# A change to a kernel

A Trainium2 kernel in Tile for eight cores. Each change is traced through the code before it is run; then its result is given, and at the end why.

## The inputs

From the reference program:

~~~python
D_MODEL = 1024
BATCH = 1
SEQ = 512
DEPTH = 2
GRID_W = 64
CTX_LEN = 256
HEAD_DIM = 64
NORM_EPS = 1e-6
NA_HEADS = 8
NA_WIN_ROWS = 8
NA_WIN_COLS = 16
NA_W = NA_HEADS * HEAD_DIM
SW_HEADS = 8
SW_KV_HEADS = 2
SW_WINDOW = 128
SW_BLOCK = 128
SW_QW = SW_HEADS * HEAD_DIM
SW_KVW = SW_KV_HEADS * HEAD_DIM
ROPE_THETA = 10000.0
ROPE_FREQS = HEAD_DIM // 4
CONV_WIDTH = 512
CONV_K = 3
D_FF = -(-8 * D_MODEL // (3 * 256)) * 256
N_BRANCHES = 3
IN_SPLITS = (NA_W, NA_W, NA_W, SW_QW, SW_KVW, SW_KVW, CONV_WIDTH, CONV_WIDTH, CONV_WIDTH, N_BRANCHES * D_MODEL)
N_IN = sum(IN_SPLITS)
kernel_name = "hybrid_dit_natten_swa_shortconv"
_drawn_inputs = setup_float32
def setup_float32(seed: int = 0) -> dict:
    key = jax.random.key(0)
    ks = jax.random.split(key, 20)
    f32 = jnp.float32
    def nrm(k, shape, scale):
        return jax.random.normal(k, shape, f32) * scale
    return {
        "x": nrm(ks[0], (BATCH, SEQ, D_MODEL), 1.0),
        "c": nrm(ks[1], (BATCH, D_MODEL), 1.0),
        "ctx": nrm(ks[2], (BATCH, CTX_LEN, D_MODEL), 1.0),
        "c_ctx": nrm(ks[3], (D_MODEL,), 1.0),
        "w_ada": nrm(ks[4], (DEPTH, D_MODEL, 6 * D_MODEL), 0.5 * D_MODEL ** -0.5),
        "b_ada": nrm(ks[5], (DEPTH, 6 * D_MODEL), 0.02),
        "norm1_g": 1.0 + nrm(ks[6], (DEPTH, D_MODEL), 0.02),
        "norm2_g": 1.0 + nrm(ks[7], (DEPTH, D_MODEL), 0.02),
        "w_in": nrm(ks[8], (DEPTH, D_MODEL, N_IN), D_MODEL ** -0.5),
        "b_gate": nrm(ks[9], (DEPTH, N_BRANCHES * D_MODEL), 0.02),
        "na_rpb": nrm(ks[10], (DEPTH, NA_HEADS, 2 * NA_WIN_ROWS - 1, 2 * NA_WIN_COLS - 1), 0.1),
        "sw_sink": nrm(ks[11], (DEPTH, SW_HEADS), 1.0),
        "conv_w": nrm(ks[12], (DEPTH, CONV_K, CONV_WIDTH), CONV_K ** -0.5),
        "w_br_a": nrm(ks[13], (DEPTH, NA_W, D_MODEL), NA_W ** -0.5),
        "w_br_b": nrm(ks[14], (DEPTH, SW_QW, D_MODEL), SW_QW ** -0.5),
        "w_br_c": nrm(ks[15], (DEPTH, CONV_WIDTH, D_MODEL), CONV_WIDTH ** -0.5),
        "w_o": nrm(ks[16], (DEPTH, D_MODEL, D_MODEL), D_MODEL ** -0.5),
        "w_ffn_up": nrm(ks[17], (DEPTH, D_MODEL, 2 * D_FF), D_MODEL ** -0.5),
        "w_ffn_down": nrm(ks[18], (DEPTH, D_FF, D_MODEL), D_FF ** -0.5),
        "final_norm_g": 1.0 + nrm(ks[19], (D_MODEL,), 0.02),
    }
def setup_float32(seed=0):
    import zlib
    import numpy as np
    out = dict(_drawn_inputs(seed))
    spreads = {}
    factors = {'norm1_g': 5.477,
     'norm2_g': 26.578,
     'b_gate': 8.0,
     'na_rpb': 64.0,
     'sw_sink': 8.0,
     'final_norm_g': 7.929}
    for name, (base, spread) in spreads.items():
        noise = np.random.default_rng([zlib.crc32(name.encode()), seed]).standard_normal(out[name].shape)
        drawn = base * np.exp(spread * noise) if base else spread * noise
        out[name] = __import__('jax').numpy.asarray(drawn.astype(out[name].dtype))
    for name, factor in factors.items():
        out[name] = (out[name] * factor).astype(out[name].dtype)
    return out
def setup_inputs():
    return {k: jnp.asarray(v).astype(jnp.bfloat16) for k, v in setup_float32(0).items()}
~~~

## The kernel

This version passes the check below. Parts that the changes do not touch are left out, as marked.

~~~python
from concourse import mybir
import concourse.bass as bass
import numpy as np
import ml_dtypes
ALU = mybir.AluOpType
ACTF = mybir.ActivationFunctionType
AXL = mybir.AxisListType
BF = mybir.dt.bfloat16
F32 = mybir.dt.float32
AX = ("core_a", "core_b", "hbm")
NEG = -1.0e30
def input_shard_spec():
    return {
        "na_rpb": (None, AX, None, None),
        "sw_sink": (None, AX),
        "conv_w": (None, None, AX),
    }
def _constants():
    ident = np.eye(128, dtype=np.float32)
    perm = np.zeros((128, 128), np.float32)
    for d in range(32):
        perm[64 + 32 + d, 64 + d] = -1.0
# ... lines 23 to 31 left out
        for g2 in range(2):
# ... lines 33 to 57 left out
def kernel(tc, ins, outs):
# ... lines 59 to 63 left out
    scr = nc.dram_tensor("rpb_pad", [2, 512], BF)
    toe = nc.dram_tensor("rpb_toe", [6, 16, 15, 32], BF)
    toe2 = nc.dram_tensor("rpb_rows", [6, 16, 8, 256], BF)
    from contextlib import ExitStack
    with ExitStack() as es:
# ... lines 69 to 75 left out
        def ps1(dt=F32):
            return pp.tile([128, 512] if dt == F32 else [128, 1024], dt, name="pb1", tag="pb1")
        def ps2():
            return pp2.tile([128, 1024], F32, name="pb2", tag="pb2")
        SYNC = mybir.DependencyInfo(mybir.DependencyClass.Sync, mybir.DependencyReason.DATA)
        def hold(dma, on):
            if on is not None:
                tc.add_manual_dep(dma.ins, on.ins.name, SYNC, reason="keep the DMA queues free for an exchange")
        flow = []
        def bulk(dma, on=None):
            hold(dma, on)
            if len(flow) >= 3:
                hold(dma, flow[-3])
            flow.append(dma)
        pid = nc.sync.partition_id()
        sy, ac = nc.sync, nc.scalar
        ksm = cp.tile([128, 384], BF, name="ksm")
        prc = cp.tile([16, 128], BF, name="prc")
        prm1 = cp.tile([128, 128], BF, name="prm1")
        prm2 = cp.tile([20, 128], BF, name="prm2")
        xall = wp.tile([128, 6, 1024], BF, name="xall", tag="wab")
        xin = [xall[:, i, :] for i in range(6)]
        epst = cp.tile([128, 1], F32, name="epst")
# ... lines 99 to 104 left out
        W = [dict(), dict()]
        def load_ada(l, part, on=None):
            wa = ins["w_ada"][l].rearrange("(k p) n -> p k n", p=128)
            if part == 0:
                t = wp.tile([128, 8, 256], BF, name="wadaA", tag="wadaA")
                bulk(sy.dma_start(out=t[:], in_=wa[:, :, 0:2048][:, :, bass.ds(pid * 256, 256)]), on)
            else:
                t = wp.tile([128, 8, 512], BF, name="wadaB", tag="wadaB")
                bulk(sy.dma_start(out=t[:], in_=wa[:, :, 2048:6144][:, :, bass.ds(pid * 512, 512)]), on)
            W[l]["ada%d" % part] = t
        def load_qkv(l, on=None):
            w = ins["w_in"][l].rearrange("(k p) n -> p k n", p=128)
            t = wp.tile([128, 8, 9, 64], BF, name="wqkv", tag="wqkv")
            def seg(i, lo, hi, off):
                (bulk if l else hold)(sy.dma_start(out=t[:, :, i, :], in_=w[:, :, lo:hi][:, :, bass.ds(off, 64)]), on)
            seg(0, 0, 512, pid * 64)
# ... lines 121 to 129 left out
        def load_gate(l, on=None):
            w = ins["w_in"][l].rearrange("(k p) n -> p k n", p=128)
            t = wp.tile([128, 8, 3, 128], BF, name="wgate", tag="wgate")
            for j in range(3):
                bulk(sy.dma_start(out=t[:, :, j, :], in_=w[:, :, 3840 + 1024 * j:4864 + 1024 * j][:, :, bass.ds(pid * 128, 128)]), on)
            W[l]["gate"] = t
        def load_br(l, on=None):
            u = wp.tile([128, 8, 512], BF, name="wc", tag="wc")
            wc = ins["w_br_c"][l].rearrange("(r p) n -> p r n", p=64)
            bulk(sy.dma_start(out=u[0:64], in_=wc[:, :, 0:512]), on)
            bulk(sy.dma_start(out=u[64:128], in_=wc[:, :, 512:1024]), on)
            t = wp.tile([128, 8, 1024], BF, name="wab", tag="wab")
            wa = ins["w_br_a"][l].rearrange("(r p) n -> p r n", p=64)
            wb = ins["w_br_b"][l].rearrange("(r p) n -> p r n", p=64)
            for i in range(2):
                bulk(sy.dma_start(out=t[0:64, 4 * i:4 * i + 4], in_=wa[:, 4 * i:4 * i + 4]), on)
                bulk(sy.dma_start(out=t[64:128, 4 * i:4 * i + 4], in_=wb[:, 4 * i:4 * i + 4]), on)
            W[l]["ab"], W[l]["c"] = t, u
        def load_wo(l, on=None):
            t = wp.tile([128, 8, 1024], BF, name="wo", tag="wo")
            wv = ins["w_o"][l].rearrange("(k p) n -> p k n", p=128)
            for i in range(4):
                bulk(sy.dma_start(out=t[:, 2 * i:2 * i + 2], in_=wv[:, 2 * i:2 * i + 2]), on)
            W[l]["o"] = t
        def load_up(l, on=None):
            t = wp.tile([128, 8, 2, 352], BF, name="wup", tag="wup")
            wv = ins["w_ffn_up"][l].rearrange("(k p) n -> p k n", p=128)
            for i in range(2):
                bulk(sy.dma_start(out=t[:, :, i, :], in_=wv[:, :, 2816 * i:2816 * (i + 1)][:, :, bass.ds(pid * 352, 352)]), on)
            W[l]["up"] = t
        def load_down(l, on=None):
            t = wp.tile([128, 3, 1024], BF, name="wdn", tag="wdn")
            for j in range(3):
                n = 128 if j < 2 else 96
                bulk(sy.dma_start(out=t[0:n, j, :], in_=ins["w_ffn_down"][l][bass.ds(pid * 352 + 128 * j, n), :]), on)
            W[l]["down"] = t
# ... lines 166 to 174 left out
        ones = cp.tile([128, 128], BF, name="ones")
        nc.vector.memset(ones[:], 1.0)
        prT = cp.tile([128, 164], F32, name="prT")
        PF, PBG, PCV, PC = 128, 136, 142, 148
# ... lines 179 to 181 left out
        dummy = cp.tile([1, 1], F32, name="dummy")
        def table(f):
            nc.scalar.activation(dummy[:], epst[0:1, 0:1], f)
        table(ACTF.Exp)
        cth = cp.tile([128, 16], F32, name="cth")
        nc.scalar.activation(cth[:], prT[:, PC:PC + 16], ACTF.Tanh, scale=0.5)
        csf = cp.tile([128, 16], F32, name="csf")
        nc.vector.scalar_tensor_tensor(out=csf[:], in0=cth[:], scalar=1.0, in1=prT[:, PC:PC + 16], op0=ALU.add, op1=ALU.mult)
        csb = cp.tile([128, 8, 2], BF, name="csb")
        nc.vector.tensor_scalar(out=csb[:].rearrange("p k v -> p v k"), in0=csf[:].rearrange("p (v k) -> p v k", v=2),
                                scalar1=0.5, scalar2=None, op0=ALU.mult)
        KNA = cp.tile([128, 768], BF, name="KNA")
        KSW = cp.tile([128, 768], BF, name="KSW")
        U = cp.tile([128, 772], BF, name="U")
        QSW = cp.tile([128, 768], BF, name="QSW")
# ... lines 197 to 202 left out
        def stream(nm, v, T):
            s = Stream()
            s.nm, s.v, s.T, s.N, s.c0, s.u0 = nm, v, T, 8 * T, (0, 512)[v], (1, 515)[v]
            s.H = cp.tile([128, 8, 8, T], BF, name="H" + nm)
            s.G = cp.tile([128, 8, 3, T], BF, name="G" + nm)
            s.C = cp.tile([128, 8, T], BF, name="C" + nm)
            s.AB = cp.tile([128, 8, T], BF, name="AB" + nm)
            s.np, s.mp = (4, 2) if v == 0 else (2, 4)
            s.DR = [cp.tile([128, 8, s.mp, T], BF, name="DR%s%d" % (nm, j)) for j in range(s.np)]
            s.xT = cp.tile([128, 8, T], F32, name="xT" + nm)
            s.H0 = s.H[:].rearrange("p r k t -> p (r k t)").rearrange("p (k n) -> p k n", k=8)
            return s
        X, C = stream("x", 0, 64), stream("c", 1, 32)
        X.pieces, C.pieces = ((0, 2), (2, 3), (5, 3)), ((0, 8),)
        def half(i):
            s = Stream()
            s.nm, s.v, s.T, s.N, s.np, s.mp, s.pieces = "cx"[i], 0, 32, 256, 2, 4, X.pieces
            sl = slice(32 * i, 32 * i + 32)
            s.H, s.xT = X.H[:, :, :, sl], X.xT[:, :, sl]
            s.DR = [X.DR[2 * i + j][:].rearrange("p r m t -> p (r m t)").rearrange("p (r m t) -> p r m t", r=8, m=4) for j in range(2)]
            return s
        HALF = [half(0), half(1)]
        mat = [cp.tile([128, 8, 4], F32, name="ma%d" % l) for l in range(2)]
        mbt = [cp.tile([128, 8, 8], F32, name="mb%d" % l) for l in range(2)]
# ... lines 227 to 230 left out
        def xchg(dst, src, **kw):
            sm = cc.sems[semi[0]]
            semi[0] += 1
            inc = cc.remote_dma_broadcast_einops(dst, src, remote_sem=sm, **kw)
            cc.wait_inc(sm, inc, acquire=[dst])
        MOD = [dict(), dict()]
        K = {}
        def bc(ap, n, t):
            return ap.to_broadcast([128, n, t])
        def ada_mm(l, part):
            nb = 2 if part == 0 else 4
            w = W[l]["ada%d" % part]
            ps = ps1()
            for mm in range(nb):
                for k in range(8):
                    nc.tensor.matmul(ps[:, 2 * mm:2 * mm + 2], lhsT=w[:, k, 128 * mm:128 * mm + 128], rhs=csb[:, k, :],
                                     start=(k == 0), stop=(k == 7))
            t = sp.tile([128, 2 * nb], F32, name="mods_s%d%d" % (l, part), bufs=1)
            nc.vector.tensor_copy(out=t[:], in_=ps[:, 0:2 * nb])
            xchg((mat if part == 0 else mbt)[l][:], t[:], repeat="R p f -> S p R f")
        def ada_fin(l, part):
            d = (mat if part == 0 else mbt)[l][:]
            n = 16 if part == 0 else 32
            md = cp.tile([128, n, 2], F32, name="mod%d_%d" % (l, part))
# ... lines 255 to 258 left out
            def scale(sc, goff, name):
                t = cp.tile([128, 8, 2], F32, name=name)
                nc.vector.scalar_tensor_tensor(out=t[:], in0=sc, scalar=1.0,
                                               in1=prT[:, goff:goff + 8].unsqueeze(2).to_broadcast([128, 8, 2]),
                                               op0=ALU.add, op1=ALU.mult)
                return t
# ... lines 265 to 271 left out
        ss0 = cp.tile([128, 6], F32, name="ss0")
        sd0 = cp.tile([128, 6], F32, name="sd0")
        rs0 = cp.tile([128, 6], F32, name="rs0")
        dg0 = cp.tile([128, 6, 128], BF, name="dg0")
        wps = ps1()
        def heat0(n):
            for _ in range(n):
                nc.tensor.matmul(wps[:, 0:384], lhsT=ident, rhs=ksm[:], start=True, stop=True)
        def sq(i):
            if i in (1, 3):
                j1 = tp.tile([128, 1024], BF, name="junk", tag="t1", bufs=1)
                nc.vector.scalar_tensor_tensor(out=j1[:], in0=xin[i], scalar=1.0, in1=xin[i], op0=ALU.mult, op1=ALU.mult,
                                               accum_out=ss0[:, i:i + 1])
            else:
                j2 = tp.tile([128, 1024], BF, name="junk2", tag="t2", bufs=1)
                nc.scalar.activation(j2[:], xin[i], ACTF.Square, accum_out=ss0[:, i:i + 1])
        def rs_diag(a, b):
            nc.scalar.activation(sd0[:, a:b], ss0[:, a:b], ACTF.Sqrt, scale=1.0 / 1024, bias=epst[:])
            nc.vector.reciprocal(rs0[:, a:b], sd0[:, a:b])
            for q in range(a, b):
                nc.vector.tensor_scalar(out=dg0[:, q, :], in0=ident, scalar1=rs0[:, q:q + 1], scalar2=None, op0=ALU.mult)
        heat0(8)
        table(ACTF.Sqrt)
        sq(0)
        ada_mm(0, 0)
# ... lines 297 to 301 left out
        sq(5)
        t_ps = ps1(BF)
        nc.tensor.transpose(t_ps[:, 0:128], prm1[:, :], ident)
        nc.vector.tensor_copy(out=prT[:, 0:128], in_=t_ps[:, 0:128])
        ada_fin(0, 0)
        def late_loads():
            scr_ap, toe_ap = scr[:, :], toe[:, :, :, :]
            offs = (0, -8, -16)
            xown = tp.tile([96, 1024], BF, name="xown", tag="xown", bufs=1)
            kbg = cp.tile([128, 768 + 256 + 1024], BF, name="kbg")
            zt = cp.tile([2, 512], BF, name="zt")
            sinkb = cp.tile([128, 2], BF, name="sinkb")
# ... lines 314 to 323 left out
            t = wp.tile([128, 8, 3, 128], BF, name="wgate", tag="wgate")
            W[0]["gate"] = t
            w = ins["w_in"][0].rearrange("(k p) n -> p k n", p=128)
            def gl(j):
                sy.dma_start(out=t[:, :, j, :], in_=w[:, :, 3840 + 1024 * j:4864 + 1024 * j][:, :, bass.ds(pid * 128, 128)])
# ... lines 329 to 331 left out
            def toe1(l):
                for i in range(3):
                    sy.dma_start(out=toe[3 * l + i].rearrange("i a j -> a i j"),
                                 in_=bass.AP(tensor=scr_ap.tensor, offset=l * 512 + 16 + 15 + offs[i], ap=[[31, 15], [-1, 16], [1, 32]]))
            def toe_2(l):
                for i in range(3):
                    idx = 3 * l + i
                    sy.dma_start(out=toe2[idx], in_=bass.AP(tensor=toe_ap.tensor, offset=idx * 7680 + 7 * 32, ap=[[480, 16], [-32, 8], [1, 256]]))
            def raw_(l):
                rr = []
                for i in range(3):
                    raw = tp.tile([128, 8, 32], BF, name="rpbraw%d%d" % (l, i), tag="rpbraw%d%d" % (l, i), bufs=1)
                    sy.dma_start(out=raw[:].rearrange("p k j -> p (k j)"), in_=toe2[3 * l + i].rearrange("c r j -> (c r) j"))
                    rr.append(raw)
                K["rr%d" % l] = rr
            toe1(0)
# ... lines 348 to 360 left out
            K["mna"] = [kbg[:, 256 * i:256 * i + 256] for i in range(3)]
            K["mprev"], K["mnext"], K["sink"] = kbg[:, 768:896], kbg[:, 896:1024], sinkb
            K["c"], K["s"] = kbg[:, 1024:1536], kbg[:, 1536:2048]
        def nab_make(l):
            row = []
            for i in range(3):
                bt = cp.tile([128, 256], BF, name="nab%d" % i, tag="nab%d" % i)
                nc.gpsimd.tensor_tensor(
                    out=bt[:].rearrange("p (g c k) -> p g k c", g=4, k=8),
                    in0=K["rr%d" % l][i][:].rearrange("p k (g c) -> p g k c", g=4),
                    in1=K["mna"][i].rearrange("p (g c k) -> p g k c", g=4, k=8), op=ALU.add)
                row.append(bt)
            K["nab%d" % l] = row
        hbg = cp.tile([128, 6], F32, name="hbg")
        convd = cp.tile([128, 6, 128], BF, name="convd")
        def warm(n, rhs):
            p = ps1()
            w = rhs.shape[-1]
            for _ in range(n):
                nc.tensor.matmul(p[:, 0:w], lhsT=ident, rhs=rhs, start=True, stop=True)
        def add_gated(s, acc, a, n, gate):
            if n != 4 or s.T != 64:
                sl = slice(a, a + n)
                t = tp.tile([128, 8, s.T], F32, name="rt", tag="rt" + s.nm, bufs=1)
                nc.vector.tensor_tensor(out=t[:, sl], in0=acc[:, 0:n * s.T].rearrange("p (m t) -> p m t", m=n),
                                        in1=bc(gate[:, sl, s.v:s.v + 1], n, s.T), op=ALU.mult)
                nc.vector.tensor_tensor(out=s.xT[:, sl], in0=s.xT[:, sl], in1=t[:, sl], op=ALU.add)
                return
            for k in range(n):
                nc.vector.scalar_tensor_tensor(out=s.xT[:, a + k, :], in0=acc[:, k * s.T:k * s.T + s.T], scalar=gate[:, a + k, s.v:s.v + 1],
                                               in1=s.xT[:, a + k, :], op0=ALU.mult, op1=ALU.add)
        def resid(s, st, acc, a, n, gate, sc):
            T, sl = s.T, slice(a, a + n)
            if a == 0:
                st["xs"] = tp.tile([128, 8, T], BF, name="xsq", tag="xsq" + s.nm, bufs=1)
                st["xn"] = tp.tile([128, 8, T], F32, name="xn", tag="xn" + s.nm, bufs=1)
            add_gated(s, acc, a, n, gate)
            nc.scalar.activation(st["xs"][:, sl], s.xT[:, sl], ACTF.Square)
            if a + n == 8:
                for b in range(0, 8, n):
                    sl = slice(b, b + n)
                    nc.vector.tensor_tensor(out=st["xn"][:, sl], in0=s.xT[:, sl], in1=bc(sc[:, sl], n, T), op=ALU.mult)
        def stat_mm(s, st, a, n):
            if a == 0:
                st["ss"] = ps1()
            for k in range(a, a + n):
                nc.tensor.matmul(st["ss"][:, 0:s.T], lhsT=ones[:], rhs=st["xs"][:, k, :], start=(k == 0), stop=(k == 7))
        def rstd(s, st, exp=True):
            T = s.T
            sd = sp.tile([128, T], F32, name="sd", tag="sd" + s.nm, bufs=1)
            nc.scalar.activation(sd[:], st["ss"][:, 0:T], ACTF.Sqrt, scale=1.0 / 1024, bias=epst[:])
            if exp:
                table(ACTF.Exp)
            rs = sp.tile([128, T], F32, name="rs", tag="rs" + s.nm, bufs=1)
            nc.vector.reciprocal(rs[:], sd[:])
            return rs
        def norm_mod(s, st, sh, keep=0, exp=True):
            T = s.T
            rs = rstd(s, st, exp)
            h = tp.tile([128, 8, T], BF, name="hs", tag="hs" + s.nm, bufs=1)
            for a, n in s.pieces:
                sl = slice(a, a + n)
                nc.vector.tensor_tensor(out=st["xn"][:, sl], in0=st["xn"][:, sl], in1=rs[:].unsqueeze(1).to_broadcast([128, n, T]), op=ALU.mult)
                nc.vector.tensor_tensor(out=h[:, sl], in0=st["xn"][:, sl], in1=bc(sh[:, sl, s.v:s.v + 1], n, T), op=ALU.add)
                xchg(s.H[:, :, sl, :], h[:, sl, :], repeat="R p k t -> S p R k t")
                if keep:
                    warm(keep, h[:, sl, :].rearrange("p k t -> p (k t)"))
        def attend(units, fillers, spread):
            live = [dict() for _ in units]
            def stage0(i):
                live[i]["S"] = ps2()
                units[i]["qk"](live[i]["S"])
            def stage1(i):
                u, d = units[i], live[i]
                n = u["n"]
                negm = sp.tile([128, 1], F32, name="negm", tag="negm")
                nc.vector.reduce_max(negm[:], d["S"][:, 0:n], axis=AXL.X, negate=True)
                d["P"] = tp.tile([128, 641], BF, name="P", tag="P")
                d["rsum"] = sp.tile([128, 1], F32, name="rsum", tag="rsum")
                nc.scalar.activation(d["P"][:, 0:n], d["S"][:, 0:n], ACTF.Exp, bias=negm[:], accum_out=d["rsum"][:])
            def stage1c(i):
                u, d = units[i], live[i]
                nk = len(u["v"])
                rinv = sp.tile([128, 1], F32, name="rinv", tag="rinv")
                nc.vector.reciprocal(rinv[:], d["rsum"][:])
                nc.vector.tensor_scalar(out=d["P"][:, 0:128 * nk], in0=d["P"][:, 0:128 * nk], scalar1=rinv[:], scalar2=None, op0=ALU.mult)
            def stage2(i):
                u, d = units[i], live[i]
                nk = len(u["v"])
                d["pt"] = ps1(BF)
                for j in range(nk):
                    nc.tensor.transpose(d["pt"][:, 128 * j:128 * j + 128], d["P"][:, 128 * j:128 * j + 128], ident)
            def stage2c(i):
                u, d = units[i], live[i]
                nk = len(u["v"])
                pt = d["pt"]
                d["PT"] = tp.tile([128, 640], BF, name="PT", tag="PT")
                if u["sw"]:
                    nc.scalar.copy(d["PT"][:, 0:nk * 128], pt[:, 0:nk * 128])
                else:
                    nc.vector.tensor_copy(out=d["PT"][:, 0:nk * 128], in_=pt[:, 0:nk * 128])
            def stage3(i):
                u, d = units[i], live[i]
                d["o"] = o = ps1()
                nk = len(u["v"])
                for j, vc in enumerate(u["v"]):
                    nc.tensor.matmul(o[:, 0:128], lhsT=vc, rhs=d["PT"][:, 128 * j:128 * j + 128], start=(j == 0), stop=(j == nk - 1))
            n = len(units)
            fl = list(fillers)
            stage0(0)
            for t in range(n + 2):
# ... lines 472 to 477 left out
                if 0 <= t - 2 < n:
                    stage2c(t - 2)
                for _ in range(-(-(t + 1) * len(fillers) // spread) + (-t * len(fillers) // spread) if t < spread else 0):
                    fl.pop(0)()
                if 0 <= t - 1 < n:
# ... lines 483 to 490 left out
        def layer(l):
            L = Layer()
            L.m, L.l = MOD[l], l
            L.buf = {}
            return L
        def rhs(L, s, k, H=None):
            if L.l == 0 and H is None:
                return s.H0[:, k, :]
            return s.H[:, :, k, :]
        def proj(L, s, w_ap):
            p = ps1()
            for k in range(8):
                L.last = nc.tensor.matmul(p[:, 0:s.N], lhsT=w_ap(k), rhs=rhs(L, s, k), start=(k == 0), stop=(k == 7))
            return p
        def to_gm(dst):
            return dst.rearrange("p (g c r) -> p r g c", g=8, r=8)
        def from_nat(src):
            return src.rearrange("p (r g c) -> p r g c", g=8, r=8)
        def tiles_qkv(L):
            L.QNA = tp.tile([128, 768], BF, name="QNA", tag="QNA", bufs=1)
            L.VTN = tp.tile([128, 768], BF, name="VTN", tag="VTN", bufs=1)
            L.VTS = tp.tile([128, 512], BF, name="VTS", tag="VTS", bufs=1)
            L.V = tp.tile([128, 13, 128], BF, name="V", tag="V", bufs=1)
            L.rawq = tp.tile([128, 512], BF, name="raw", tag="raw")
            L.rawk = tp.tile([128, 512], BF, name="raw", tag="raw")
        def ev_q(L, p):
            nc.scalar.mul(L.rawq[:], p, 0.125)
            nc.scalar.mul(to_gm(L.QNA[:, 0:512]), from_nat(p), 0.125)
        def ev_k(L, p):
            nc.vector.tensor_copy(out=L.rawk[:], in_=p)
            nc.vector.tensor_copy(out=to_gm(KNA[0:64, 0:512]), in_=from_nat(p[0:64]))
        def ev_v(L, p):
            nc.scalar.copy(to_gm(L.VTN[:, 0:512]), from_nat(p))
            nc.scalar.copy(L.VTS[:], p)
        def ev_kc(L, p):
            nc.scalar.copy(KNA[0:64, 512:768], p[0:64, 0:256])
            nc.scalar.copy(KSW[64:128, 512:768], p[64:128, 0:256])
        def ev_vc(L, p):
            nc.scalar.copy(L.VTN[:, 512:768], p[:, 0:256])
        def rope(raw, dst):
            pr = ps1()
            nc.tensor.matmul(pr[:], lhsT=perm, rhs=raw[:], start=True, stop=True)
            t1 = tp.tile([128, 512], F32, name="t1", tag="t1", bufs=1)
            nc.gpsimd.tensor_tensor(out=t1[64:128], in0=raw[64:128], in1=K["c"][64:128], op=ALU.mult)
            t2 = tp.tile([128, 512], F32, name="t2", tag="t2", bufs=1)
            nc.vector.tensor_tensor(out=t2[64:128], in0=pr[64:128], in1=K["s"][64:128], op=ALU.mult)
            nc.vector.tensor_tensor(out=dst[64:128, 0:512], in0=t1[64:128], in1=t2[64:128], op=ALU.add)
        def v_tokens(L, part):
            V, VTN, VTS = L.V, L.VTN, L.VTS
            lo, hi = ((0, 7), (7, 11), (11, 13))[part]
            srcs = [VTN[:, 64 * s:64 * s + 128] for s in range(7)] + [VTS[:, 128 * n:128 * n + 128] for n in range(4)] + \
                   [VTN[:, 512 + 128 * j:640 + 128 * j] for j in range(2)]
            vp = ps1(BF)
            for i in range(lo, hi):
                nc.tensor.transpose(vp[:, 128 * (i - lo):128 * (i - lo) + 128], srcs[i], ident)
            ov = V[:, lo:hi, :].rearrange("p a b -> p (a b)")
            (nc.vector.tensor_copy if part == 1 else nc.scalar.copy)(ov, vp[:, 0:128 * (hi - lo)])
        def q_ctx(L, p):
            nc.scalar.mul(L.QNA[:, 512:768], p[:, 0:256], 0.125)
            nc.scalar.mul(QSW[:, 512:768], p[:, 0:256], 0.125)
        def conv1(L, s):
            N = s.N
            p3 = proj(L, s, lambda k: W[L.l]["qkv"][:, k, 384:512])
            cxs = tp.tile([128, N], BF, name="cxs", tag="cxs" + s.nm, bufs=1)
            cgs = tp.tile([128, N], BF, name="cgs", tag="cgs" + s.nm, bufs=1)
            nc.scalar.copy(cxs[64:128, :], p3[0:64, 0:N])
            nc.scalar.copy(cgs[64:128, :], p3[64:128, 0:N])
            L.buf["conv" + s.nm] = (cxs, cgs)
        def conv2(L, s):
            conv2_out(L, s, proj(L, s, lambda k: W[L.l]["qkv"][:, k, 448:576]))
        def conv2_out(L, s, p4):
            N, u0 = s.N, s.u0
            cxs, cgs = L.buf["conv" + s.nm]
            nc.scalar.copy(cgs[0:64, :], p4[0:64, 0:N])
            nc.vector.tensor_tensor(out=U[64:128, u0:u0 + N], in0=p4[64:128, 0:N], in1=cxs[64:128, :], op=ALU.mult)
        def halves(L, s, w_ap, done):
            b = []
            def part(k0):
                if k0 == 0:
                    b.append(ps1())
                for k in range(k0, k0 + 4):
                    nc.tensor.matmul(b[0][:, 0:s.N], lhsT=w_ap(k), rhs=rhs(L, s, k), start=(k == 0), stop=(k == 7))
                if k0:
                    done(b[0])
            return [lambda: part(0), lambda: part(4)]
        def conv2_parts(L, s):
            return halves(L, s, lambda k: W[L.l]["qkv"][:, k, 448:576], lambda p: conv2_out(L, s, p))
        def gate_parts(L, s, j):
            return halves(L, s, lambda k: W[L.l]["gate"][:, k, j, :], lambda p: gate_out(L, s, j, p))
        def conv3(L, s):
            N, u0 = s.N, s.u0
            cgs = L.buf["conv" + s.nm][1]
            y = ps1()
            for j in range(3):
                nc.tensor.matmul(y[:, 0:N], lhsT=convd[:, 3 * L.l + j, :], rhs=U[:, u0 - 1 + j:u0 - 1 + j + N],
                                 start=(j == 0), stop=(j == 2))
            cs = tp.tile([128, 8, s.T], BF, name="cs", tag="cs" + s.nm, bufs=1)
            nc.vector.tensor_tensor(out=cs[:].rearrange("p s t -> p (s t)"), in0=y[:, 0:N], in1=cgs[:], op=ALU.mult)
            xchg(s.C[:], cs[:], rearrange="R p S t -> S p R t")
        def gate(L, s, j):
            gate_out(L, s, j, proj(L, s, lambda k: W[L.l]["gate"][:, k, j, :]))
        def gate_out(L, s, j, p):
            if j == 0:
                L.buf["g" + s.nm] = tp.tile([128, 8, 3, s.T], BF, name="gs", tag="gs" + s.nm, bufs=1)
            g = L.buf["g" + s.nm]
            nc.scalar.activation(g[:, :, j, :], p[:, 0:s.N].rearrange("p (s t) -> p s t", s=8), ACTF.Tanh,
                                 scale=0.5, bias=hbg[:, 3 * L.l + j:3 * L.l + j + 1])
            if j == 2:
                xchg(s.G[:], g[:], rearrange="R p S j t -> S p R j t")
        def units_x(L):
            l, V = L.l, L.V
            ab = L.buf["abx"] = tp.tile([128, 8, 64], BF, name="ab_s", tag="absx", bufs=1)
# ... lines 603 to 605 left out
            for b in range(4):
                def qk(S, b=b):
                    s0 = starts[b]
                    q = L.QNA[:, 128 * b:128 * b + 128]
                    nc.tensor.matmul(S[:, 0:256], lhsT=q, rhs=KNA[:, 64 * s0:64 * s0 + 256], start=True, stop=False)
                    nc.tensor.matmul(S[:, 0:256], lhsT=ident, rhs=nab[(0, 1, 1, 2)[b]][:], start=False, stop=True)
                    nc.tensor.matmul(S[:, 256:512], lhsT=q, rhs=KNA[:, 512:768], start=True, stop=True)
                def out(o, b=b):
                    nc.vector.tensor_copy(
                        out=ab[0:64, :, 16 * b:16 * b + 16].rearrange("p r (g c) -> p g r c", g=2),
                        in_=o[0:64, 0:128].rearrange("p (g c r) -> p g r c", g=2, r=8))
                s0 = starts[b]
                na_u = dict(qk=qk, n=512, v=[V[:, s0, :], V[:, s0 + 2, :], V[:, 11, :], V[:, 12, :]], out=out, sw=False)
                n = b
                blocks = [x for x in (n - 1, n, n + 1) if 0 <= x < 4]
                kk = 256 + 128 * len(blocks)
                def qk2(S, n=n, blocks=blocks, kk=kk):
                    q = QSW[:, 128 * n:128 * n + 128]
                    nc.tensor.matmul(S[:, 0:256], lhsT=q, rhs=KSW[:, 512:768], start=True, stop=True)
                    for i, kb in enumerate(blocks):
                        r = S[:, 256 + 128 * i:384 + 128 * i]
                        nc.tensor.matmul(r, lhsT=q, rhs=KSW[:, 128 * kb:128 * kb + 128], start=True, stop=(kb == n))
                        if kb != n:
                            nc.tensor.matmul(r, lhsT=ident, rhs=K["mprev"] if kb < n else K["mnext"], start=False, stop=True)
                    nc.tensor.matmul(S[:, kk:kk + 1], lhsT=ident, rhs=K["sink"][:, l:l + 1], start=True, stop=True)
                def out2(o, n=n):
                    nc.scalar.copy(ab[64:128, 2 * n:2 * n + 2, :].rearrange("p s t -> p (s t)"), o[64:128, 0:128])
                sw_u = dict(qk=qk2, n=kk + 1, v=[V[:, 11, :], V[:, 12, :]] + [V[:, 7 + kb, :] for kb in blocks], out=out2, sw=True)
                units += [sw_u, na_u]
            return units
        def units_c(L):
            V = L.V
            ab = L.buf["abc"] = tp.tile([128, 8, 32], BF, name="ab_c", tag="absc", bufs=1)
            units = []
            for n in range(2):
                def qk(S, n=n):
                    nc.tensor.matmul(S[:, 0:256], lhsT=L.QNA[:, 512 + 128 * n:640 + 128 * n], rhs=KNA[:, 512:768], start=True, stop=True)
                def out(o, n=n):
                    nc.vector.tensor_copy(out=ab[0:64, 4 * n:4 * n + 4, :].rearrange("p s t -> p (s t)"), in_=o[0:64, 0:128])
                def qk2(S, n=n):
                    nc.tensor.matmul(S[:, 0:256], lhsT=QSW[:, 512 + 128 * n:640 + 128 * n], rhs=KSW[:, 512:768], start=True, stop=True)
                    nc.tensor.matmul(S[:, 256:257], lhsT=ident, rhs=K["sink"][:, 0:1], start=True, stop=True)
                def out2(o, n=n):
                    nc.scalar.copy(ab[64:128, 4 * n:4 * n + 4, :].rearrange("p s t -> p (s t)"), o[64:128, 0:128])
                v = [V[:, 11, :], V[:, 12, :]]
                units += [dict(qk=qk, n=256, v=v, out=out, sw=False), dict(qk=qk2, n=257, v=v, out=out2, sw=True)]
            return units
        def send_ab(L, s):
            xchg(s.AB[:], L.buf["ab" + s.nm][:], rearrange="R p S t -> S p R t")
        def merge_c(L, s):
            T = s.T
            Wc = W[L.l]["c"]
            C0, C1 = ps1(), ps1()
            for mi in range(4):
                for R in range(8):
                    nc.tensor.matmul(C0[:, mi * T:mi * T + T], lhsT=Wc[0:64, R, 128 * mi:128 * mi + 128], rhs=s.C[0:64, R, :],
                                     start=(R == 0), stop=(R == 7))
                    nc.tensor.matmul(C1[:, mi * T:mi * T + T], lhsT=Wc[64:128, R, 128 * mi:128 * mi + 128], rhs=s.C[64:128, R, :],
                                     start=(R == 0), stop=(R == 7))
            L.buf["t" + s.nm] = tp.tile([128, 8, T], F32, name="mtc", tag="mtc" + s.nm, bufs=1)
# ... lines 666 to 668 left out
        def gate_c(L, s, g):
            T = s.T
            t, (C0, C1) = L.buf["t" + s.nm], L.buf["C" + s.nm]
            nc.vector.scalar_tensor_tensor(out=t[:, 4 * g:4 * g + 4], in0=s.G[:, 4 * g:4 * g + 4, 2, :], scalar=1.0,
                                           in1=(C0, C1)[g][:, 0:4 * T].rearrange("p (m t) -> p m t", m=4), op0=ALU.add, op1=ALU.mult)
        def merge_ab(L, s, a, n):
            T = s.T
            Wab = W[L.l]["ab"]
            if a == 0:
                L.buf["mg" + s.nm] = tp.tile([128, 8, T], BF, name="mg", tag="mg" + s.nm, bufs=1)
            mg, tcs = L.buf["mg" + s.nm], L.buf["t" + s.nm]
            AB = ps2()
            A, B = AB[:, 0:512], AB[:, 512:1024]
            for mi in range(n):
                cm = (a + mi) * 128
                for R in range(8):
                    i = nc.tensor.matmul(A[:, mi * T:mi * T + T], lhsT=Wab[0:64, R, cm:cm + 128], rhs=s.AB[0:64, R, :],
                                         start=(R == 0), stop=(R == 7))
                    L.ab_mm = i
                    nc.tensor.matmul(B[:, mi * T:mi * T + T], lhsT=Wab[64:128, R, cm:cm + 128], rhs=s.AB[64:128, R, :],
                                     start=(R == 0), stop=(R == 7))
            sl = slice(a, a + n)
            t = []
            for j, src in ((0, A), (1, B)):
                t.append(tp.tile([128, n, T], F32, name="mt%d" % j, tag="mt%d" % j + s.nm, bufs=1))
                nc.vector.scalar_tensor_tensor(out=t[j][:], in0=s.G[:, sl, j, :], scalar=1.0,
                                               in1=src[:, 0:n * T].rearrange("p (m t) -> p m t", m=n), op0=ALU.add, op1=ALU.mult)
            nc.vector.tensor_tensor(out=tcs[:, sl], in0=tcs[:, sl], in1=t[0][:], op=ALU.add)
            nc.vector.tensor_tensor(out=mg[:, sl], in0=tcs[:, sl], in1=t[1][:], op=ALU.add)
        def wo_x(L, half, accs):
            mg, Wo, T = L.buf["mgx"], W[L.l]["o"], 64
            for g in range(2):
                if half == 1 or g == 0:
                    accs.append(ps1())
                for mi in range(4):
                    cm = (4 * g + mi) * 128
                    o = (mi if half else 4 * g + mi) * T
                    for k in range(4 * half, 4 * half + 4):
                        nc.tensor.matmul(accs[-1][:, o:o + T], lhsT=Wo[:, k, cm:cm + 128], rhs=mg[:, k, :],
                                         start=(k % 4 == 0), stop=(k % 4 == 3))
            if half == 0:
                add_gated(X, accs[0], 0, 8, L.m["g1"])
        def wo_c(L, s):
            mg, Wo, T = L.buf["mg" + s.nm], W[L.l]["o"], 32
            acc = ps1()
            for mi in range(8):
                for k in range(8):
                    nc.tensor.matmul(acc[:, mi * T:mi * T + T], lhsT=Wo[:, k, 128 * mi:128 * mi + 128], rhs=mg[:, k, :],
                                     start=(k == 0), stop=(k == 7))
            return acc
        def up(L, s, *js):
            Wu, N = W[L.l]["up"], s.N
            acc = []
            for j in js:
                acc += [(ps1(), j, 0), (ps1(), j, 1)]
            for a, n in s.pieces if len(js) > 1 else ((0, 8),):
                for ps, j, i in acc:
                    mw = 128 if j < 2 else 96
                    for k in range(a, a + n):
                        L.up_mm = nc.tensor.matmul(ps[0:mw, 0:N], lhsT=Wu[:, k, i, 128 * j:128 * j + mw], rhs=s.H[:, :, k, :],
                                                   start=(k == 0), stop=(k == 7))
            for x, j in enumerate(js):
                up_out(L, s, j, acc[2 * x][0], acc[2 * x + 1][0])
        def up_out(L, s, j, pg, pu):
            if j == 0:
                L.buf["at" + s.nm] = tp.tile([128, 3, s.N], BF, name="actt", tag="actt" + s.nm, bufs=1)
            at, N = L.buf["at" + s.nm], s.N
            mw = 128 if j < 2 else 96
            th = tp.tile([128, 512], F32, name="th", tag="t%d" % (1 + j % 2), bufs=1)
            nc.scalar.activation(th[0:mw, 0:N], pg[0:mw, 0:N], ACTF.Tanh, scale=0.5)
            nc.vector.scalar_tensor_tensor(out=th[0:mw, 0:N], in0=th[0:mw, 0:N], scalar=1.0, in1=pg[0:mw, 0:N],
                                           op0=ALU.add, op1=ALU.mult)
            nc.vector.scalar_tensor_tensor(out=at[0:mw, j, :], in0=th[0:mw, 0:N], scalar=0.5,
                                           in1=pu[0:mw, 0:N], op0=ALU.mult, op1=ALU.mult)
        def up_parts(L, s, j):
            acc = []
            def mm(i):
                acc.append(ps1())
                mw = 128 if j < 2 else 96
                for k in range(8):
                    L.up_mm = nc.tensor.matmul(acc[-1][0:mw, 0:s.N], lhsT=W[L.l]["up"][:, k, i, 128 * j:128 * j + mw], rhs=s.H[:, :, k, :],
                                               start=(k == 0), stop=(k == 7))
            return [lambda: mm(0), lambda: mm(1), lambda: up_out(L, s, j, acc[0], acc[1])]
        def down(L, s, mm, act=False):
            T, N, mp = s.T, s.N, s.mp
            at, wd = L.buf["at" + s.nm], W[L.l]["down"]
            if mm % mp == 0:
                L.buf["ds" + s.nm] = tp.tile([128, 8, mp, T], BF, name="dss", tag="dss" + s.nm)
            ds_ = L.buf["ds" + s.nm]
            acc = ps1()
            for j in range(3):
                mw = 128 if j < 2 else 96
                nc.tensor.matmul(acc[:, 0:N], lhsT=wd[0:mw, j, 128 * mm:128 * mm + 128], rhs=at[0:mw, j, :],
                                 start=(j == 0), stop=(j == 2))
            o, i = ds_[:, :, mm % mp, :], acc[:, 0:N].rearrange("p (s t) -> p s t", s=8)
            if mm % 2 or act:
                nc.scalar.copy(o, i)
            else:
                nc.vector.tensor_copy(out=o, in_=i)
            if mm % mp == mp - 1:
                xchg(s.DR[mm // mp][:], ds_[:], rearrange="R p S m t -> S p R m t")
        def sums(L, s, pc, sacc):
            T, mp = s.T, s.mp
            per = 4 if s.v == 0 else 8
            if (pc * mp) % per == 0:
                sacc.append(ps2())
            o = (pc * mp % per) * T
            for R in range(8):
                nc.tensor.matmul(sacc[-1][:, o:o + mp * T], lhsT=ident, rhs=s.DR[pc][:, R], start=(R == 0), stop=(R == 7))
        L = layer(0)
        tiles_qkv(L)
        wq = W[0]["qkv"]
        m0 = MOD[0]
        pq = ps2()
        def q_k(k):
            nc.tensor.matmul(pq[:, 0:512], lhsT=wq[:, k, 0:128], rhs=X.H0[:, k, :], start=(k == 0), stop=(k == 7))
        def c_k(k):
            tcx = ps1()
            for i in range(2):
                nc.tensor.matmul(tcx[:, 128 * i:128 * i + 128], lhsT=xin[4 + i][:, 128 * k:128 * k + 128], rhs=dg0[:, 4 + i, :], start=True, stop=True)
            nc.scalar.activation(C.H0[:, k, :], tcx[:, 0:256], ACTF.Identity, scale=m0["s1"][:, k, 1:2], bias=m0["sh1"][:, k, 1:2])
        for k in range(8):
            tx = ps1()
            for i in range(4):
                nc.tensor.matmul(tx[:, 128 * i:128 * i + 128], lhsT=xin[i][:, 128 * k:128 * k + 128], rhs=dg0[:, i, :], start=True, stop=True)
            if k in (3, 6):
                nc.scalar.activation(X.H0[:, k, :], tx[:, 0:512], ACTF.Identity, scale=m0["s1"][:, k, 0:1], bias=m0["sh1"][:, k, 0:1])
            else:
                nc.vector.tensor_scalar(out=X.H0[:, k, :], in0=tx[:, 0:512], scalar1=m0["s1"][:, k, 0:1],
                                        scalar2=m0["sh1"][:, k, 0:1], op0=ALU.mult, op1=ALU.add)
            if k == 0:
                rs_diag(4, 6)
# ... lines 801 to 816 left out
        ev_kc(L, p)
        t_ps = ps1(BF)
        nc.tensor.transpose(t_ps[:, 0:20], prm2[:, :], ident[0:20, 0:20])
        nc.vector.tensor_copy(out=prT[:, 128:148], in_=t_ps[:, 0:20])
        nc.vector.tensor_scalar(out=hbg[:], in0=prT[:, PBG:PBG + 6], scalar1=0.5, scalar2=None, op0=ALU.mult)
        ev_vc(L, proj(L, C, lambda k: wq[:, k, 256:384]))
        q_ctx_p = proj(L, C, lambda k: wq[:, k, 0:128])
        table(ACTF.Exp)
        nab_make(0)
        q_ctx(L, q_ctx_p)
# ... lines 827 to 830 left out
        for i in range(3):
            nc.gpsimd.tensor_scalar(out=convd[:, i, :], in0=sel, scalar1=prT[:, PCV + i:PCV + i + 1], scalar2=None, op0=ALU.mult)
        u = units_x(L)
        u = [u[0], u[2], u[1], u[4], u[3], u[6], u[5], u[7]]
# ... lines 835 to 837 left out
        for i in range(3, 6):
            nc.gpsimd.tensor_scalar(out=convd[:, i, :], in0=sel, scalar1=prT[:, PCV + i:PCV + i + 1], scalar2=None, op0=ALU.mult)
        t_ps = ps1(BF)
        for k in range(8):
            nc.tensor.transpose(t_ps[:, 96 * k:96 * k + 96], K["xown"][:, 128 * k:128 * k + 128], ident[0:96, 0:96])
        tv = t_ps[:, 0:768].rearrange("p (k t) -> p k t", k=8)
        nc.scalar.copy(X.xT[:], tv[:, :, 0:64])
        nc.scalar.copy(C.xT[:], tv[:, :, 64:96])
        merge_c(L, X)
        conv1(L, C)
        ada_fin(0, 1)
        m = MOD[0]
        merge_ab(L, X, 0, 4)
        load_up(0, L.ab_mm)
        load_ada(1, 0)
        load_down(0)
        merge_ab(L, X, 4, 4)
        conv2(L, C)
        table(ACTF.Sqrt)
        st, accs = {}, []
        wo_x(L, 0, accs)
        warm(2, K["c"])
        wo_x(L, 1, accs)
        for g in range(2):
            resid(X, st, accs[1 + g], 4 * g, 4, m["g1"], m["s2"][:, :, 0:1])
        conv3(L, C)
        stat_mm(X, st, 0, 4)
        stat_mm(X, st, 4, 4)
        norm_mod(X, st, m["sh2"])
        u0, u1, u2 = [up_parts(L, X, j) for j in range(3)]
        def u0_end():
            u0[1]()
            u0[2]()
        def gates_c():
            for j in range(3):
                gate(L, C, j)
            warm(3, K["c"])
        def u0_start():
            u0[0]()
            load_ada(1, 1, L.up_mm)
            load_qkv(1)
            load_gate(1)
        attend(units_c(L), [gates_c, lambda: ada_mm(1, 0), u0_start, u0_end, u1[0]], 6)
        send_ab(L, C)
        for f in u1[1:] + u2:
            f()
        table(ACTF.Sqrt)
        merge_c(L, C)
        merge_ab(L, C, 0, 8)
        down(L, X, 0, act=True)
        down(L, X, 1)
        acc = wo_c(L, C)
        st = {}
        resid(C, st, acc, 0, 8, m["g1"], m["s2"][:, :, 1:2])
        for mm in range(2, 4):
            down(L, X, mm, act=True)
        stat_mm(C, st, 0, 8)
        norm_mod(C, st, m["sh2"])
        sx = []
        for mm in range(4, 8):
            down(L, X, mm)
        sums(L, X, 0, sx)
        ada_mm(1, 1)
# ... lines 901 to 906 left out
        v0[2]()
        table(ACTF.Sqrt)
        sums(L, X, 2, sx)
        sums(L, X, 3, sx)
        st = {}
        resid(X, st, sx[0], 0, 4, m["g2"], m1["s1"][:, :, 0:1])
        v1[0]()
        stat_mm(X, st, 0, 4)
        resid(X, st, sx[1], 4, 4, m["g2"], m1["s1"][:, :, 0:1])
        stat_mm(X, st, 4, 4)
        norm_mod(X, st, m1["sh1"])
        for f in v1[1:] + v2:
            f()
        ada_fin(1, 1)
        for mm in range(8):
            down(L, C, mm)
        L0 = L
        L = layer(1)
        tiles_qkv(L)
        wq = W[1]["qkv"]
        nab_make(1)
        pq, pk = ps1(), ps1()
        for a, n in X.pieces:
            for p, w0 in ((pq, 0), (pk, 128)):
# ... lines 931 to 933 left out
        ev_k(L, pk)
        table(ACTF.Sqrt)
        sc_ = []
        sums(L0, C, 0, sc_)
        sums(L0, C, 1, sc_)
        st = {}
        resid(C, st, sc_[0], 0, 8, MOD[0]["g2"], m1["s1"][:, :, 1:2])
        p = proj(L, X, lambda k: wq[:, k, 256:384])
        stat_mm(C, st, 0, 8)
# ... lines 943 to 949 left out
        ev_kc(L, proj(L, C, lambda k: wq[:, k, 128:256]))
        load_br(1, L.last)
        load_wo(1)
        ev_vc(L, proj(L, C, lambda k: wq[:, k, 256:384]))
        v_tokens(L, 2)
        m = m1
        u = units_x(L)
        u = [u[0], u[2], u[1], u[4], u[3], u[6], u[5], u[7]]
        attend(u, conv2_parts(L, X) + [lambda: conv3(L, X)] + gate_parts(L, X, 0) + gate_parts(L, X, 1) + gate_parts(L, X, 2), 8)
        send_ab(L, X)
        warm(2, K["c"])
        merge_c(L, X)
        merge_ab(L, X, 0, 4)
        load_up(1, L.ab_mm)
        load_down(1)
        merge_ab(L, X, 4, 4)
        table(ACTF.Sqrt)
        st, accs = {}, []
        wo_x(L, 0, accs)
        wo_x(L, 1, accs)
        for g in range(2):
            resid(X, st, accs[1 + g], 4 * g, 4, m["g1"], m["s2"][:, :, 0:1])
            stat_mm(X, st, 4 * g, 4)
        warm(10, K["c"])
        norm_mod(X, st, m["sh2"], exp=False)
        warm(8, K["c"])
        A, B = HALF
        for s in HALF:
            up(L, s, 0, 1)
            up(L, s, 2)
        table(ACTF.Sqrt)
        fg = prT[:, PF:PF + 8].unsqueeze(2)
        ov = outs[0][0].rearrange("(r h p) n -> h p r n", p=32, h=2)
        def resid2(s, acc):
            st = {}
            for g in range(2):
                sums(L, s, g, acc)
                resid(s, st, acc[g], 4 * g, 4, m["g2"], fg)
            return st
        def end2(i, s, st, mid=lambda: None):
            stat_mm(s, st, 0, 8)
            rs = rstd(s, st, False)
            yb = tp.tile([128, 8, 32], BF, name="yb", tag="hs" + s.nm, bufs=1)
            nc.vector.tensor_tensor(out=yb[:], in0=st["xn"][:], in1=rs[:].unsqueeze(1).to_broadcast([128, 8, 32]), op=ALU.mult)
            mid()
            os_ = tp.tile([128, 512], BF, name="os", tag="os%d" % i, bufs=1)
            for g in range(2):
                op = ps1(BF)
                for k in range(4):
                    nc.tensor.transpose(op[0:32, 128 * k:128 * k + 128], yb[:, 4 * g + k, :], ident)
                po = slice(64 * i + 32 * g, 64 * i + 32 * g + 32)
                if g and i:
                    nc.vector.tensor_copy(out=os_[po, :], in_=op[0:32, 0:512])
                else:
                    nc.scalar.copy(os_[po, :], op[0:32, 0:512])
                xchg(oall[po], os_[po, :], repeat="R p f -> S p R f")
                nc.sync.dma_start(out=ov[i][:, :, 512 * g:512 * g + 512], in_=oall[po])
        sA, sB = [], []
        for mm in range(8):
            down(L, A, mm)
        for mm in range(8):
            down(L, B, mm, act=True)
        stA, stB = resid2(A, sA), []
        end2(0, A, stA, lambda: stB.append(resid2(B, sB)))
        end2(1, B, stB[0])
~~~

## The check

Each version is built for the chip and then run in the instruction-level simulator with its race detector on. The run must end, and the outputs must be finite and agree with the reference within bounds. A version can fail by a data race, a semaphore race, a deadlock, NaN or inf, wrong values, a read of memory that it has not written, or a refusal by the build. The simulator fills memory that was never written with NaN and refuses most reads of bytes that still belong to an earlier tile. Tile gives a tile its slot at its first write; tiles of one tag take their slots in the order in which the code first writes them, while other ready work may be reordered; a deadlock over slots is found when the kernel is built.

## Change 1, to the kernel above

~~~diff
--- before.py
+++ after.py
@@ -379,6 +379,11 @@
             for _ in range(n):
                 nc.tensor.matmul(p[:, 0:w], lhsT=ident, rhs=rhs, start=True, stop=True)
         def add_gated(s, acc, a, n, gate):
+            if isinstance(acc, list):
+                for k in range(n):
+                    nc.vector.scalar_tensor_tensor(out=s.xT[:, a + k, :], in0=acc[a + k], scalar=gate[:, a + k, s.v:s.v + 1],
+                                                   in1=s.xT[:, a + k, :], op0=ALU.mult, op1=ALU.add)
+                return
             if n != 4 or s.T != 64:
                 sl = slice(a, a + n)
                 t = tp.tile([128, 8, s.T], F32, name="rt", tag="rt" + s.nm, bufs=1)
@@ -389,13 +394,16 @@
             for k in range(n):
                 nc.vector.scalar_tensor_tensor(out=s.xT[:, a + k, :], in0=acc[:, k * s.T:k * s.T + s.T], scalar=gate[:, a + k, s.v:s.v + 1],
                                                in1=s.xT[:, a + k, :], op0=ALU.mult, op1=ALU.add)
-        def resid(s, st, acc, a, n, gate, sc):
+        def resid(s, st, acc, a, n, gate, sc, vsq=False):
             T, sl = s.T, slice(a, a + n)
             if a == 0:
                 st["xs"] = tp.tile([128, 8, T], BF, name="xsq", tag="xsq" + s.nm, bufs=1)
                 st["xn"] = tp.tile([128, 8, T], F32, name="xn", tag="xn" + s.nm, bufs=1)
             add_gated(s, acc, a, n, gate)
-            nc.scalar.activation(st["xs"][:, sl], s.xT[:, sl], ACTF.Square)
+            if vsq:
+                nc.vector.tensor_tensor(out=st["xs"][:, sl], in0=s.xT[:, sl], in1=s.xT[:, sl], op=ALU.mult)
+            else:
+                nc.scalar.activation(st["xs"][:, sl], s.xT[:, sl], ACTF.Square)
             if a + n == 8:
                 for b in range(0, 8, n):
                     sl = slice(b, b + n)
@@ -695,19 +703,24 @@
                                                in1=src[:, 0:n * T].rearrange("p (m t) -> p m t", m=n), op0=ALU.add, op1=ALU.mult)
             nc.vector.tensor_tensor(out=tcs[:, sl], in0=tcs[:, sl], in1=t[0][:], op=ALU.add)
             nc.vector.tensor_tensor(out=mg[:, sl], in0=tcs[:, sl], in1=t[1][:], op=ALU.add)
-        def wo_x(L, half, accs):
+        def wo_x(L, half, out):
             mg, Wo, T = L.buf["mgx"], W[L.l]["o"], 64
-            for g in range(2):
-                if half == 1 or g == 0:
-                    accs.append(ps1())
-                for mi in range(4):
-                    cm = (4 * g + mi) * 128
-                    o = (mi if half else 4 * g + mi) * T
-                    for k in range(4 * half, 4 * half + 4):
-                        nc.tensor.matmul(accs[-1][:, o:o + T], lhsT=Wo[:, k, cm:cm + 128], rhs=mg[:, k, :],
-                                         start=(k % 4 == 0), stop=(k % 4 == 3))
+            def mm(p, m, lo, hi):
+                for k in range(lo, hi):
+                    nc.tensor.matmul(p, lhsT=Wo[:, k, 128 * m:128 * m + 128], rhs=mg[:, k, :], start=(k == 0), stop=(k == 7))
             if half == 0:
-                add_gated(X, accs[0], 0, 8, L.m["g1"])
+                out += [ps1()[:, 0:T] for _ in range(4)]
+                t = ps2()
+                out += [t[:, 0:T], t[:, 512:512 + T]]
+                for m in range(6):
+                    mm(out[m], m, 0, 4)
+            else:
+                for m in range(6):
+                    mm(out[m], m, 4, 8)
+                t = ps2()
+                for m in (6, 7):
+                    out.append(t[:, (m - 6) * T:(m - 6) * T + T])
+                    mm(out[m], m, 0, 8)
         def wo_c(L, s):
             mg, Wo, T = L.buf["mg" + s.nm], W[L.l]["o"], 32
             acc = ps1()
@@ -856,10 +869,9 @@
         table(ACTF.Sqrt)
         st, accs = {}, []
         wo_x(L, 0, accs)
-        warm(2, K["c"])
         wo_x(L, 1, accs)
         for g in range(2):
-            resid(X, st, accs[1 + g], 4 * g, 4, m["g1"], m["s2"][:, :, 0:1])
+            resid(X, st, accs, 4 * g, 4, m["g1"], m["s2"][:, :, 0:1])
         conv3(L, C)
         stat_mm(X, st, 0, 4)
         stat_mm(X, st, 4, 4)
@@ -968,7 +980,7 @@
         wo_x(L, 0, accs)
         wo_x(L, 1, accs)
         for g in range(2):
-            resid(X, st, accs[1 + g], 4 * g, 4, m["g1"], m["s2"][:, :, 0:1])
+            resid(X, st, accs, 4 * g, 4, m["g1"], m["s2"][:, :, 0:1])
             stat_mm(X, st, 4 * g, 4)
         warm(10, K["c"])
         norm_mod(X, st, m["sh2"], exp=False)
@@ -984,7 +996,7 @@
             st = {}
             for g in range(2):
                 sums(L, s, g, acc)
-                resid(s, st, acc[g], 4 * g, 4, m["g2"], fg)
+                resid(s, st, acc[g], 4 * g, 4, m["g2"], fg, vsq=True)
             return st
         def end2(i, s, st, mid=lambda: None):
             stat_mm(s, st, 0, 8)
~~~

### Trace

1. The diff, in order.
   - `add_gated`: a new branch for `isinstance(acc, list)`. It reads `acc[a + k]` and `gate`, updates `s.xT[:, a + k, :]`, and returns.
   - `resid`: new argument `vsq=False`. When true, `st["xs"][:, sl]` comes from a vector `tensor_tensor` multiply instead of a scalar `Square`.
   - `wo_x`: rewritten. Half 0 takes four `pb1` tiles and one `pb2` tile. Half 1 takes a second `pb2` tile. The early `add_gated(X, accs[0], 0, 8, ...)` is gone.
   - Layer 0: `warm(2, K["c"])` removed, and `resid` now gets `accs`.
   - Layer 1: `resid` gets `accs`.
   - `resid2`: passes `vsq=True`.

2. List branch, dispatch. Which calls take it? `resid(X, st, accs, ...)` in both layers, where `st, accs = {}, []` makes a list. The others pass `sx[0]`, `sx[1]`, `sc_[0]`, `acc` from `wo_c` (a tile) and `acc[g]` in `resid2`, where `sums` appended `ps2()` tiles. None of those is a list, so they keep their path.

3. List branch, indices. For g=0, a=0, n=4, it reads `acc[0]`..`acc[3]`. For g=1, a=4, it reads `acc[4]`..`acc[7]`. Half 0 leaves 4 + 2 = 6 entries and half 1 appends two, so the length is 8. `out +=` on a parameter extends the caller's list in place. Each entry is [128, 64] fp32 in PSUM; `s.xT[:, a + k, :]` is [128, 64] in SBUF; the scalar `gate[:, a + k, 0:1]` is [128, 1]. The Trainium skill allows a VectorE instruction one tensor input from PSUM, and there is only one here.

4. Arithmetic of the rewritten product. The old code added the k=0..3 part to `xT` and then the k=4..7 part, each times g1. The new code forms one sum over k=0..7 and multiplies once. Columns `128 * m:128 * m + 128` equal the old `(4 * g + mi) * 128`.
   - m=0: half 0 issues k=0 with start, then k=1..3; half 1 issues k=4..7, with stop at 7.
   - m=5 runs the same way on `t[:, 512:576]`.
   - m=7 runs k=0..7 in half 1 on `t[:, 64:128]`.
   
   Every output has one start and one stop, so the sum is the same to rounding.

5. Accumulation groups left open over other groups. Six groups are open after half 0. Does one start clear another's bits? By the Trainium skill the clear covers the whole 2 KiB bank over the quadrants written, so two open groups in one bank would lose data. The groups m=0..3 sit in four separate `pb1` tiles, each one bank. m=4 is at column 0 and m=5 at column 512 of a 1024-column fp32 tile; 512 × 4 = 2048 bytes, so m=5 is in the second bank. Six groups therefore occupy six banks.
   
   In half 1, m=6 and m=7 share a bank. But `mm(out[m], m, 0, 8)` finishes m=6 before the start of m=7, and m=7's matmuls write only columns 64..127. The clear removes bits, not data, so m=6 keeps its sum.

6. PSUM slots. The pool depths are in left-out lines. Are four `pb1` tiles available together? `up(L, s, 0, 1)` opens four `ps1()` accumulators and walks `s.pieces` of lengths 2, 3, 3 over all four, so the printed kernel already keeps four partial sums open. With four one-bank slots, at most four banks remain, giving two `pb2` slots. `sums(L, X, 2, sx)` likewise writes a second `pb2` tile before `resid(X, st, sx[0], ...)` in code order.

7. Deadlock at layer 0. Code order on `pb1`: the tile of `conv2(L, C)`, then four from `wo_x`, then `y` of `conv3`. `conv2_out` reads its tile with no need of `wo_x`, so that slot frees. `wo_x` half 1 takes no `pb1`, and the removed `warm(2, K["c"])` would have asked for a fifth there while the four were open. The four are freed by `resid` g=0, which needs only m=0..3 complete, and `conv3` comes after it.
   
   On `pb2`: the two `merge_ab` tiles, then `t` of half 0, then `t` of half 1. The merge tiles free after their `scalar_tensor_tensor` reads, which wait on `s.G` and `AB` matmuls and on nothing in `wo_x`. Were there only one `pb2` slot, the first `t` would still be read by k=0,1 of g=1 before m=6 is needed. No wait points backwards.

8. Deadlock at layer 1. Here `stat_mm(X, st, 4 * g, 4)` sits inside the loop. For g=0 it takes `ps1()` for `ss` after `resid` g=0 has read `accs[0]`..`accs[3]`, whose four slots are then releasable. `ss` stays open through g=1, whose inputs `accs[4]`..`accs[7]` are in `pb2`. `warm(10, K["c"])` follows with three other slots. The loop can proceed.

9. Lifetime of `ps1()[:, 0:T]`. Only the access pattern is kept, not the tile name. Could the slot be freed before half 1? The release depends on all accessors of the tile, and both the half 1 matmuls and the vector read go through that access pattern. Freeing by Python reference is not shown anywhere, so nothing supports an early release.

10. Engines on one bank. VectorE reads `accs[6]` while TensorE might still write `accs[7]` in the same bank. In code order both groups precede the reads, and same-bank pairs of two engines within a tensor are serialised. The other six entries each have a bank to themselves, and only columns 0..63 of those banks are read, all of them written.

11. `mg` reads. Half 0 reads `mg[:, 0..3]`, written by `merge_ab(L, X, 0, 4)`; half 1 reads `mg[:, 4..7]`, from `merge_ab(L, X, 4, 4)`, and m=6,7 read both. All are written earlier in code under `L.buf["mgx"]`.

12. Removed early add. It used the `rtx` tile with T=64. Does anything still need that size? `HALF[1]` has nm "x" and T=32, and its `rt` is [128, 8, 32], written on `sl` and read on the same `sl`. The tag now has a smaller largest tile, so SBUF shrinks. `X.xT` is complete before g=0's square, because `add_gated` writes 0..3 before `xs[:, 0:4]` is formed.

13. `vsq`. `st["xs"]` is bf16; both inputs are `s.xT[:, sl]`, [128, 4, 32] fp32 in SBUF from partition 0, so both start in the same quadrant. The op is an elementwise multiply, not an accumulation, and the code already writes bf16 `mg` from fp32 inputs with `tensor_tensor`. `stat_mm(s, st, 0, 8)` reads all eight chunks after g=0 and g=1 wrote them. For half A the slice is columns 0..31 of `xT`, for B 32..63, so they do not overlap.

14. Removed `warm` in layer 0. Its only product was a PSUM tile that nothing reads, and no wait on data hangs on it. The order and number of `xchg` calls are unchanged, so `cc.sems` indices are unchanged.

15. Weighing. The riskiest new access is the set of six groups open across the two halves. `out += [t[:, 0:T], t[:, 512:512 + T]]` closes it, since it keeps m=4 and m=5 in different banks. Slot demand of four `pb1` plus two `pb2` fits what `up` and `sums` already ask. What remains open is the unprinted pool depth and how the builder tracks a tile kept only as a slice. The forecast is a pass.

Verdict before the run: it passes the check (chance of passing: 88 in 100).

### Result

The version passed the check.

## Why change 1 passed

A near version deadlocked:

~~~text
concourse.bass_interp.DeadlockException: Deadlock detected!
Tile pb1_1162 (needed by I-1163, InstMatmult from kernel.py::380) is waiting for a slot of tag 'pb1' (without tag= or offset=, a tile's tag is its name) of pool 'ps1' (bufs=4); all of that tag's slots are held by pb1_1133, pb1_1134, pb1_1135, pb1_1136.
If the tiles on a line above must be live at the same time, raise bufs= for their tag or give some of them another tag.
Core 0, ins I-1164, InstMatmult from kernel.py::380 deadlocked waiting for instruction I-1163, InstMatmult from kernel.py::380 to start in instruction I-1164
[cut]
~~~

From that version to this one:

~~~diff
--- before.py
+++ after.py
@@ -870,5 +870,4 @@
         st, accs = {}, []
         wo_x(L, 0, accs)
-        warm(2, K["c"])
         wo_x(L, 1, accs)
         for g in range(2):
~~~

The tightest point is tag `pb1`, which the near version's message gives as `bufs=4`. Half 0 of `wo_x` takes all four with `out += [ps1()[:, 0:T] for _ in range(4)]`, and those slots stay held until half 1 issues `mm(out[m], m, 4, 8)` and `resid` reads `accs[0]` to `accs[3]`.

In the near version `warm(2, K["c"])` stood between the halves. Its `p = ps1()` is a fifth `pb1` tile, first written before half 1. The message shows this: `pb1_1162`, needed by matmul I-1163, waits while `pb1_1133` to `pb1_1136` hold every slot. Tiles of one tag are first written in code order, so those four are the `wo_x` tiles: their release needs half 1's matmuls, which come behind the warm matmuls on TensorE. The message names tiles, not that back edge.

Removing the call leaves no `pb1` request between the halves; half 1 takes only `ps2()`. In layer 0 the next `pb1` tile is `y` in `conv3`, after both `resid` calls. In layer 1 it is `ss`, after `resid` with g=0.

The old `wo_x` tolerated the warm call because half 0 took only one of the four `pb1` slots, and `add_gated(X, accs[0], 0, 8, L.m["g1"])` already read that tile in half 0.

The sums hold because each open group has its own 2 KiB bank; `t[:, 512:512 + T]` starts at byte 2048.

On a chip. No chip run of this version is shown, and a pass in the simulator leaves that open.

The trace in hindsight. The forecast was right. Step 7 decided it: the removed warm "would have asked for a fifth there while the four were open", which the near version's message confirms.

Step 8 holds too: `ss` is one of four `pb1` slots, so `warm(10, K["c"])` has three others. Step 12 overstates one point: before g=0's square only chunks 0 to 3 of `X.xT` are complete, since 4 to 7 are updated in g=1; that square reads only 0 to 3, so the conclusion stands.

Steps 6 and 7 rested on left-out pool depths; the message now gives 4 for `pb1`. The `pb2` depth stays unprinted. Step 7's single-slot aside is sound by the code: half 1's k=4..7 for m=4,5 precede the second `t`, and `resid` reads `accs[4]` and `accs[5]` before it needs `accs[6]`, so the first `t` can be released; that case was not run. The pass settles step 9's doubt about sliced tiles in the simulator.

To carry over. When a change keeps accumulators open across two calls, count the slots of their tag and look for any helper between the calls, even a warm-up matmul, that takes one more tile of that tag before the accumulators can be read.
